# A change to a kernel

A Trainium2 kernel in raw Bass. Each change is traced through the code before it is run; then its result is given, and at the end why.

## The inputs

From the reference program:

~~~python
D_MODEL = 1024
BATCH = 1
SEQ = 1024
DEPTH = 1
DEC_BATCH = 8
DEC_SEQ = 8
PAST_LEN = 2048
PAGE_SIZE = 128
GLA_HEADS = 4
GLA_DK = 128
GLA_DV = 256
GLA_RANK = 16
GLA_TAU = 16.0
GLA_CHUNK = 64
SWA_HEADS = 16
SWA_KV_HEADS = 2
SWA_GROUP = SWA_HEADS // SWA_KV_HEADS
SWA_HEAD_DIM = 64
WINDOW = 128
SWA_BLOCK = WINDOW
PEER_HEADS = 8
PEER_NKEYS = 128
PEER_N_EXPERTS = PEER_NKEYS * PEER_NKEYS
PEER_QDIM = 256
PEER_HALF = PEER_QDIM // 2
PEER_TOPK = 16
PEER_BLOCK = 256
EPS = 1e-6
GLA_QK = GLA_HEADS * GLA_DK
GLA_V = GLA_HEADS * GLA_DV
SWA_Q = SWA_HEADS * SWA_HEAD_DIM
SWA_KV = SWA_KV_HEADS * SWA_HEAD_DIM
IN_SIZES = (GLA_QK, GLA_QK, GLA_V, GLA_V, GLA_RANK, SWA_Q, SWA_KV, SWA_KV, D_MODEL, D_MODEL)
IN_WIDTH = sum(IN_SIZES)
kernel_name = "gla_swa_sink_peer_hybrid_step"
_drawn_inputs = setup_inputs
def setup_inputs(seed: int = 0) -> dict:
    key = jax.random.key(seed)
    ks = jax.random.split(key, 24)
    f32 = jnp.float32
    nrm = lambda k, shp, s: jax.random.normal(k, shp, f32) * s
    win_buf = min(WINDOW, PAST_LEN)
    return {
        "x_prompt": nrm(ks[0], (BATCH, SEQ, D_MODEL), 1.0),
        "x_sample": nrm(ks[1], (DEC_BATCH, DEC_SEQ, D_MODEL), 1.0),
        "cache_win_k": nrm(ks[2], (DEPTH, DEC_BATCH, win_buf, SWA_KV_HEADS, SWA_HEAD_DIM), 1.0),
        "cache_win_v": nrm(ks[3], (DEPTH, DEC_BATCH, win_buf, SWA_KV_HEADS, SWA_HEAD_DIM), 1.0),
        "state_gla": nrm(ks[4], (DEPTH, DEC_BATCH, GLA_HEADS, GLA_DK, GLA_DV), 1.0),
        "norm_mix": 1.0 + nrm(ks[5], (DEPTH, D_MODEL), 0.02),
        "w_in": nrm(ks[6], (DEPTH, D_MODEL, IN_WIDTH), D_MODEL ** -0.5),
        "gla_w_decay": nrm(ks[7], (DEPTH, GLA_RANK, GLA_QK), GLA_RANK ** -0.5),
        "gla_b_decay": nrm(ks[8], (DEPTH, GLA_QK), 0.1),
        "gla_norm": 1.0 + nrm(ks[9], (DEPTH, GLA_DV), 0.02),
        "swa_sinks": nrm(ks[10], (DEPTH, SWA_HEADS), 0.5),
        "w_branch_a": nrm(ks[11], (DEPTH, GLA_V, D_MODEL), GLA_V ** -0.5),
        "w_branch_b": nrm(ks[12], (DEPTH, SWA_Q, D_MODEL), SWA_Q ** -0.5),
        "w_out": nrm(ks[13], (DEPTH, D_MODEL, D_MODEL), D_MODEL ** -0.5),
        "norm_ffn": 1.0 + nrm(ks[14], (DEPTH, D_MODEL), 0.02),
        "peer_w_q": nrm(ks[15], (DEPTH, D_MODEL, PEER_HEADS * PEER_QDIM), D_MODEL ** -0.5),
        "peer_keys1": nrm(ks[16], (DEPTH, PEER_HEADS, PEER_NKEYS, PEER_HALF), PEER_HALF ** -0.5),
        "peer_keys2": nrm(ks[17], (DEPTH, PEER_HEADS, PEER_NKEYS, PEER_HALF), PEER_HALF ** -0.5),
        "peer_u": nrm(ks[18], (DEPTH, PEER_N_EXPERTS, D_MODEL), D_MODEL ** -0.5),
        "peer_v": nrm(ks[19], (DEPTH, PEER_N_EXPERTS, D_MODEL), PEER_HEADS ** -0.5),
        "norm_final": 1.0 + nrm(ks[20], (D_MODEL,), 0.02),
    }
def setup_inputs(seed=0):
    import zlib
    import numpy as np
    out = dict(_drawn_inputs(seed))
    spreads = {}
    factors = {'gla_norm': 3.549, 'swa_sinks': 8.0, 'norm_final': 8.688, 'norm_ffn': 3.212}
    for name, (base, spread) in spreads.items():
        noise = np.random.default_rng([zlib.crc32(name.encode()), seed]).standard_normal(out[name].shape)
        drawn = base * np.exp(spread * noise) if base else spread * noise
        out[name] = __import__('jax').numpy.asarray(drawn.astype(out[name].dtype))
    for name, factor in factors.items():
        out[name] = (out[name] * factor).astype(out[name].dtype)
    return out
~~~

## The kernel

This version passes the check below. Parts that the changes do not touch are left out, as marked.

~~~python
import math
from contextlib import ExitStack
import concourse.bass as bass
from concourse import mybir
F32 = mybir.dt.float32
F32R = mybir.dt.float32r
U32 = mybir.dt.uint32
ALU = mybir.AluOpType
ACT = mybir.ActivationFunctionType
AX_X = mybir.AxisListType.X
P = 128
D = 1024
KT = D // P
SEQ = 1024
SEQS = 8
STEPS = 8
NSAMP = SEQS * STEPS
TOK = SEQ + NSAMP
TILES = SEQ // P
BANK = 512
GLA_HEADS, DK, DV, RANK = 4, 128, 256, 16
# ... lines 22 to 25 left out
SWA_HEADS, KV_HEADS, HD, WINDOW = 16, 2, 64, 128
GROUP = SWA_HEADS // KV_HEADS
MASKED = -1e30
HEADS, NKEYS, HALF, TOPK = 8, 128, 128, 16
# ... lines 30 to 32 left out
def wait(eng, sem, value):
    if not isinstance(value, int) or value > 0:
        eng.wait_ge(sem, value)
class Chain:
    def __init__(self, eng, sem):
        self.eng, self.sem, self.n = eng, sem, 0
# ... lines 39 to 53 left out
WIDTH = 2 * P
SMALL = RANK + 2 * KV_HEADS * HD
KV = KV_HEADS * HD
# ... lines 57 to 63 stand in the diff
BLOCK = 3 * P
class Span:
    def __init__(self, first, count, before, base, stretch):
        self.first, self.count = first, count
        self.n = count * P
        self.blocks = self.n // BLOCK
        self.index = before.index + 1 if before else 0
        self.item0 = before.item0 + before.items if before else 0
        self.tiles0 = before.tiles0 + before.count if before else 0
        self.blocks0 = before.blocks0 + before.blocks if before else 0
        self.base, self.stretch = base, stretch
        self.chunk_item, x = [0], 12.0
        self.item_x, self.item_us = [], []
# ... lines 77 to 83 left out
        self.decay_x = x + 2.0
        for kind in KINDS:
# ... lines 86 to 90 left out
        self.items = len(self.item_x)
        self.chunk_item.append(self.items)
        self.end_x = x
    def at(self, x):
        return self.base + self.stretch * x
    def end(self):
        return self.at(self.end_x + 4.0)
    def low_items(self):
        return range(self.count + self.blocks, self.count + 2 * self.blocks)
    def items_until(self, kind):
        return self.chunk_item[len(KINDS) - KINDS[::-1].index(kind) + 1]
    def last_item(self, c):
        return self.item0 + self.chunk_item[c + 1] - 1
def merged(*streams):
    waiting = []
    for n, stream in enumerate(streams):
        place = next(stream, None)
        if place is not None:
            waiting.append((place, n, stream))
    while waiting:
        first = min(waiting, key=lambda item: item[:2])
        waiting.remove(first)
        place = next(first[2], None)
        if place is not None:
            waiting.append((max(place, first[0]), first[1], first[2]))
GROUP_TILES = 3
FEED_TILES = ((0,), (1, 2), (3, 4, 5), (6, 7, 8))
# ... lines 118 to 121 left out
MIX_US = 80.0
SAMPLE_US = 150.0
# ... lines 124 to 132 stand in the diff
    U_RING, V_RING = 8, 8
    RING = 3
    BR_PIECES, WO_PIECES, WQ_PIECES = KT, D // WIDTH, HEADS
    PIECES = BR_PIECES + WO_PIECES + WQ_PIECES
    x_dram, u_dram, v_dram, y_dram = i_("x"), i_("u"), i_("v"), o_["y"]
    with ExitStack() as ctx:
        def sb(name, shape, dt=F32):
            return ctx.enter_context(nc.sbuf_tensor(name, shape, dt))
# ... lines 141 to 145 left out
        S = sb("S", [P, GLA_HEADS, DV])
        g_final = sb("e_g_final", [P, D])
        def shared(fill):
            room = Room()
# ... lines 150 to 166 stand in the diff
                r.w, r.wl = [], []
                for part in range(2):
                    with nc.sbuf_tensor(f"{tag}w{part}", [P, KT * SMALL], F32) as raw:
# ... lines 170 to 176 stand in the diff
        top_idx = sb("e_top_idx", [P, 2, TOPK], U32)
        top_idxf = sb("e_top_idxf", [P, 2, TOPK])
# ... lines 179 to 197 left out
        stat = sb("e_stat", [P, 8])
# ... lines 199 to 213 left out
        zw = sb("e_zw", [P, 2, QUAD, 32 * LANE + 31])
        hy = sb("e_hy", [P, D])
        yo = sb("e_yo", [P, D])
        v_ring = sb("e_v_rows", [P, V_RING, D])
        with nc.sbuf_tensor("m_low", [P, HOLD_AT], F32):
# ... lines 219 to 230 stand in the diff
            r.kk = sb("kk", [P, KV_HEADS, 2, P])
            r.vv = sb("vv", [P, 2, KV])
            r.mask = sb("mask", [P, 2, 2 * P])
# ... lines 234 to 241 stand in the diff
            r.kp = sb("kp", [P, 2, P])
            r.kpT = sb("kpT", [P, 2, P])
            r.scm = sb("scm", [P, 2, P])
            r.s = sb("s", [P, SWA_HEADS, 2 * P])
# ... lines 246 to 251 stand in the diff
            r.k = sb("n_k", [P, GLA_HEADS, N])
            r.b = sb("n_b", [P, GLA_HEADS, N])
            r.v = sb("n_v", [P, D])
            r.gate = sb("n_gate", [P, D])
            r.oa = sb("n_oa", [P, D])
            r.obT = sb("n_obT", [P, KT, N])
            r.stat = sb("n_stat", [P, 4, GLA_HEADS])
# ... lines 259 to 280 left out
            r.pT = sb("n_pT", [P, SEQS, P])
            r.pT_new = sb("n_pT_new", [STEPS, SEQS, P])
# ... lines 283 to 288 stand in the diff
            r.gates = sb("f_gates", [P, 2, 2, BLOCK])
            r.xn = sb("f_xn", [P, 2, D])
# ... lines 291 to 297 stand in the diff
        A.oaT, A.obT = M.oaT, M.obT
        stage_ps = pb("X", [P, 5 * BANK])
# ... lines 300 to 327 left out
        m_done = sem("j_m_done")
        staged = sem("j_staged")
        stored = [sem(f"j_stored{s}") for s in range(3)]
        z_done = sem("j_z_done")
# ... lines 332 to 342 stand in the diff
        gate_ready = sem("m_gate_ready")
# ... lines 344 to 351 left out
        rel_ready = sem("m_rel_ready")
        ex_done = sem("m_ex_done")
        kq_ready = sem("m_kq_ready")
        sc_done = sem("m_sc_done")
        kpT_ready = sem("m_kpT_ready")
        scm_ready = sem("m_scm_ready")
        su_done = sem("m_su_done")
# ... lines 359 to 462 left out
        def feed_of(t):
# ... lines 464 to 470 stand in the diff
            if t == 0:
                feed_at[0] = (max(place, early.end()) + 2.0, 0.95)
        feed_at[1] = (max(place, feed_at[0][0] + feed_us(0) * feed_at[0][1]) + 4.0, 1.05)
        place = feed_at[1][0] + (feed_us(1) + 6.0) * feed_at[1][1]
        for g in range(2, FEEDS):
            stretch = (1.05, 1.25)[g - 2]
            spans.append(Span(GROUP_TILES * (g - 1), GROUP_TILES, spans[-1], place, stretch))
            place = spans[-1].end() + 8.0
            for t in MIX_PHASES[g - 1]:
                mix_at[t] = (place, stretch)
                place += MIX_US * stretch
            if g == FEEDS - 1:
                sample_at = (place + 16.0, stretch)
# ... lines 484 to 490 stand in the diff
        def mix(t, x):
            base, stretch = mix_at[t]
            return base + stretch * x
        def sample(x):
            base, stretch = sample_at
            return base + stretch * x
# ... lines 497 to 503 left out
        for g in range(1, FEEDS):
            first = (FEED_TILES[g][0] * HEADS - 2) * TOPK
# ... lines 506 to 508 left out
        def at(t, h=0, k=0.0):
            if t < LAST:
                return at_slot((t * HEADS + h) * TOPK + k)
            if t == LAST:
                return at_slot(LAST * P + (h * (TOPK // 2) + k) * 1.5)
            return at_slot(LAST * P + P * 0.75 + (h * TOPK + k) * 0.5)
# ... lines 515 to 529 left out
        def held(g, kind, i):
            return kind in TOKEN_KINDS and g.first + i < LAST
        def held_by(t, kind):
            span = spans[t // GROUP_TILES]
            return span.item0 + span.items_until(kind)
# ... lines 535 to 540 stand in the diff
            return early_ps if g.index == 0 else late_ps
        def chunk_view(buffer, c):
            width = SMALL if c == 0 else WIDTH
# ... lines 544 to 548 left out
        def project_rows(sp, g, r):
            yield g.at(0.0)
            if g.index:
                after_feed(sp, g.index)
            sp.dma_start(r.g_mix[:, :], i_("g_mix").to_broadcast([P, D])).then_inc(j_consts, 16)
            sp.dma_start(r.w_decay[:, :], i_("w_decay")).then_inc(j_consts, 16)
            sp.dma_start(r.b_decay[:, :], i_("b_decay")).then_inc(j_consts, 16)
            for i in range(g.count):
                yield x_at(g, i - 2) + 4.5
                n = g.tiles0 + i
                wait(sp, j_turned, 2 * (n - 1))
                row = (g.first + i) * P
                sp.dma_start(r.x[:, i % 2, :], x_dram[row:row + P, :]).then_inc(x_in[i % 2], 16)
        def project_weights(sp, g, r):
            for c in range(CHUNKS):
                yield g.at(0.5) if c < 2 else g.at(g.item_x[g.chunk_item[c - 1] - 1] + 4.5)
                q = CHUNKS * g.index + c
                if c < 2 and g.index:
                    after_feed(sp, g.index)
                if c >= 2:
                    sp.wait_ge(m_done, g.last_item(c - 2) + 1)
                if c == 0:
                    sp.dma_start(r.w[q % 2][:, :], i_("w_small").rearrange("p k n -> p (k n)")).then_inc(w_in[q % 2], 16)
                else:
                    sp.dma_start(r.w[q % 2][:, 0:KT * WIDTH], i_("w_big")[c - 1]).then_inc(w_in[q % 2], 16)
        def project_out(sp, g, r):
            def put(n, dst, src):
                item = g.item0 + n
                sp.wait_ge(staged, item + 1)
                sp.dma_start(dst, src).then_inc(stored[item % 3], 16)
            def out_at(n):
                return g.at(g.item_x[n] + g.item_us[n] + 2.0)
            def stage(n, width):
                return r.stage[:, (g.item0 + n) % 3, 0:width]
            n = 0
            for i in range(g.count):
                yield out_at(n)
                row = (g.first + i) * P
                put(n, z_kv[row:row + P, :], stage(n, 2 * KV))
                n += 1
            for b in range(g.blocks):
                yield out_at(n)
                col = g.first * P + b * BLOCK
                put(n, z_kT[:, col:col + BLOCK], stage(n, BLOCK))
                n += 1
            n += g.blocks
            for c, kind in enumerate(KINDS):
                nth = c - KINDS.index(kind)
                if kind in TOKEN_KINDS:
                    col = TOKEN_KINDS[kind] + nth * WIDTH
                    for i in range(g.count):
                        yield out_at(n)
                        row = (g.first + i) * P
                        if not held(g, kind, i):
                            put(n, z_tok[row:row + P, col:col + WIDTH], stage(n, WIDTH))
                        n += 1
                else:
# ... lines 606 to 627 stand in the diff
                yield x_at(g, i) + 0.5
                act.wait_ge(x_in[i % 2], 16 * (x_loads(g, i) + 1))
                act.activation(r.junk[:, :], r.x[:, i % 2, :], ACT.Square, accum_out=r.stat[:, i, 0:1]).then_inc(j_sq, 1)
                yield x_at(g, i) + 1.5
                act.wait_ge(j_rt_in, n + 1)
                act.activation(r.stat[:, i, 2:3], r.stat[:, i, 1:2], ACT.Sqrt).then_inc(j_rt, 1)
# ... lines 634 to 661 left out
        def project_take(act, g, r):
            def take_at(n):
                return g.at(g.item_x[n] + g.item_us[n] + 0.5)
            def take(n, width, func, scale=1.0):
                item = g.item0 + n
                act.wait_ge(m_done, item + 1)
                wait(act, stored[item % 3], 16 * stores_before(item))
                act.activation(r.stage[:, item % 3, 0:width], ps_of(g)[item % 3][:, 0:width], func, scale=scale).then_inc(staged, 1)
# ... lines 670 to 678 left out
            for b in range(g.blocks):
                yield take_at(n)
                item = g.item0 + n
                act.wait_ge(m_done, item + 1)
                act.activation(r.low[:, b * BLOCK:(b + 1) * BLOCK], ps_of(g)[item % 3][0:RANK, 0:BLOCK], ACT.Copy).then_inc(staged, 1)
                n += 1
            for c, kind in enumerate(KINDS):
                func = {"gg": ACT.Silu, "ga": ACT.Sigmoid, "gb": ACT.Sigmoid}.get(kind, ACT.Copy)
                nth = c - KINDS.index(kind)
                for i in range(g.count if kind in TOKEN_KINDS else 2 * g.blocks):
                    yield take_at(n)
                    if held(g, kind, i):
                        item = g.item0 + n
# ... lines 692 to 706 stand in the diff
                act.wait_ge(abs_done, 3 * head + 2)
                act.activation(r.la, r.la, ACT.Ln, bias=1.0).then_inc(abs_done, 1)
        def project_norm_dve(dve, chain, g, r):
            for i in range(g.count):
# ... lines 711 to 713 left out
                dve.tensor_scalar(r.stat[:, i, 1:2], r.stat[:, i, 0:1], 1.0 / D, EPS, ALU.mult, ALU.add).then_inc(j_rt_in, 1)
# ... lines 715 to 717 left out
                if i == 0:
                    dve.wait_ge(j_consts, 48 * (g.index + 1))
                dve.scalar_tensor_tensor(out=r.x[:, i % 2, :], in0=r.x[:, i % 2, :], scalar=r.stat[:, i, 3:4],
                                         in1=r.g_mix[:, :], op0=ALU.mult, op1=ALU.mult).then_inc(j_xn, 1)
        def project_low_rows(dve, g, r):
            for i in range(g.count):
                n = g.tiles0 + i
                for c in range(2):
                    yield turn_at(g, i) + 1.5 + 0.8 * c
                    dve.wait_ge(xh_ready, 2 * n + c + 1)
                    cols = slice(i * P, (i + 1) * P)
# ... lines 729 to 738 left out
        def project_decay_dve(dve, chain, g, r):
            for j in range(GLA_HEADS):
                head = GLA_HEADS * g.index + j
                yield decay_at(g, j) + 1.5
                dve.wait_ge(j_consts, 48 * (g.index + 1))
                wait(dve, b_ready, head)
                for b in range(g.blocks):
                    dve.wait_ge(z_done, GLA_HEADS * g.blocks0 + g.blocks * j + b + 1)
                    dve.tensor_scalar(r.z[:, b * BLOCK:(b + 1) * BLOCK], z_ps[b][:, 0:BLOCK], r.b_decay[:, j:j + 1], None,
                                      ALU.add).then_inc(z_taken, 1)
                yield decay_at(g, j) + 6.0 * g.blocks * g.stretch
                dve.wait_ge(abs_done, 3 * (head + 1))
                chain.link(dve.scalar_tensor_tensor(out=r.z, in0=r.z, scalar=0.0, in1=r.la, op0=ALU.min, op1=ALU.subtract))
                yield decay_at(g, j) + 7.0 * g.blocks * g.stretch
                for i in range(g.count):
                    cols = slice(i * P, (i + 1) * P)
# ... lines 755 to 761 stand in the diff
                yield turn_at(g, i)
                pe.wait_ge(j_xn, n + 1)
# ... lines 764 to 769 left out
        def project_products(pe, g, r):
            def product(n, c, width, lhs, rhs, first, last_of_chunk):
                item, q = g.item0 + n, CHUNKS * g.index + c
                wait(pe, staged, item - 2)
                out = ps_of(g)[item % 3][:, 0:width]
                for k in range(KT):
# ... lines 776 to 780 left out
                    if k == KT - 1:
                        last.then_inc(m_done, 1)
# ... lines 783 to 816 left out
        def project_decay(pe, g, r):
            for j in range(GLA_HEADS):
                yield decay_at(g, j)
                pe.wait_ge(staged, g.item0 + g.count + 2 * g.blocks)
                pe.wait_ge(j_consts, 48 * (g.index + 1))
                pe.wait_ge(xl_ready, 2 * (g.tiles0 + g.count))
                for b in range(g.blocks):
                    done = GLA_HEADS * g.blocks0 + g.blocks * j + b
                    if j:
# ... lines 826 to 837 stand in the diff
            sp.dma_start(M.sq[:, :, :], z_feat[8:16, :, t * P:(t + 1) * P].rearrange("h p n -> p h n")).then_inc(swa_in, 16)
# ... lines 839 to 846 left out
        def mix_phase(t):
            return [n for n, tiles in enumerate(MIX_PHASES) if t in tiles][0]
        def mix_first(t):
            return t == MIX_PHASES[mix_phase(t)][0]
        def mix_last(t):
            return t == MIX_PHASES[mix_phase(t)][-1]
        def mix_loads(sp, t):
            if mix_first(t):
# ... lines 855 to 864 stand in the diff
                sp.dma_start(M.sinks[:, :], i_("sinks").to_broadcast([P, SWA_HEADS])).then_inc(m_consts, 16)
# ... lines 866 to 873 stand in the diff
                load_values(sp, t + 1)
        def group_place(t):
            g = feed_of(t)
            i = t - FEED_TILES[g][0]
            return g, i, slice(i * P, (i + 1) * P)
        def mix_out(sp, t):
            yield mix(t, 71.0)
            sp.wait_ge(oa_ready, t + 1)
            sp.dma_start(oa_rows[t], M.oa[:, :]).then_inc(oa_stored, 16)
            yield mix(t, 81.5)
            sp.wait_ge(obT_ready, 2 * (t + 1))
            sp.dma_start(ob_cols[t].rearrange("p (k n) -> p k n", k=KT), M.obT[:, t % GROUP_TILES, :, :]).then_inc(ob_stored, 16)
        def mix_copies(sp):
            yield mix(MIX_PHASES[-1][0], 30.0)
            for dst, src in ((o_["pk"], z_kv[SEQ - WINDOW:SEQ, 0:KV]), (o_["pv"], z_kv[SEQ - WINDOW:SEQ, KV:2 * KV])):
                sp.dma_start(dst, src).then_inc(out_copied, 16)
            for dst, src, new in ((o_["sk"], i_("cache_k_rows"), 0), (o_["sv"], i_("cache_v_rows"), KV)):
                sp.dma_start(dst[:, 0:WINDOW - STEPS, :], src[:, STEPS:WINDOW, :]).then_inc(out_copied, 16)
                sp.dma_start(dst[:, WINDOW - STEPS:WINDOW, :],
                             z_kv[SEQ:TOK, new:new + KV].rearrange("(b s) c -> b s c", s=STEPS)).then_inc(out_copied, 16)
            yield mix(TILES - 1, 68.0)
            sp.wait_ge(S_ready, GLA_HEADS * TILES)
            sp.dma_start(o_["ps"].rearrange("h d e -> d h e"), S[:, :, :]).then_inc(out_copied, 16)
# ... lines 897 to 908 left out
            return (ps_a, ps_c)[i % 2]
# ... lines 910 to 916 stand in the diff
            for j in range(SUBS):
                ref = M.b[:, s, h, j * SUB + SUB // 2:j * SUB + SUB // 2 + 1]
                act.activation(M.rel[:, h % 2, j, :], M.b[:, s, h, :], ACT.Exp, bias=ref, scale=-1.0)
            act.activation(M.qt[:, h % 2, :], M.qt[:, h % 2, :], ACT.Exp)
            act.activation(M.eb[:, h % 2, :], M.b[:, s, h, :], ACT.Exp)
            act.activation(M.kp[:, h % 2, :], M.b[:, s, h, :], ACT.Exp, bias=M.b[:, s, h, P - 1:P], scale=-1.0).then_inc(ex_done, 1)
        def norm_squares(act, r, t, n):
            for h in range(GLA_HEADS):
                if h == 0:
                    act.wait_ge(o_done, GLA_HEADS * (t + 1))
                act.activation(r.oa[0:n, h * DV:(h + 1) * DV], O[0:n, h * DV:(h + 1) * DV], ACT.Square,
                               accum_out=r.stat[0:n, 0, h:h + 1]).then_inc(m_sq, 1)
        def out_take(act, t, h):
            act.wait_ge(o_done, GLA_HEADS * t + h + 1)
            cols = slice(h * DV, (h + 1) * DV)
# ... lines 932 to 934 left out
            act.activation(M.squares[:, cols], out_of(h), ACT.Square, accum_out=M.stat[:, 0, h:h + 1]).then_inc(o_taken, 1)
        def norm_root(act, r, t, n):
            act.wait_ge(m_rt_in, t + 1)
            act.activation(r.stat[0:n, 2, :], r.stat[0:n, 1, :], ACT.Sqrt).then_inc(m_rt, 1)
# ... lines 939 to 978 left out
        def mix_turn_act(act, t):
            g, i, cols = group_place(t)
# ... lines 981 to 985 left out
        def mix_turn(pe, t):
            g, i, cols = group_place(t)
            for c in range(2):
# ... lines 989 to 991 left out
                for j in range(4):
                    k = 4 * c + j
                    last = pe.transpose(turn_ps(c)[:, j * P:(j + 1) * P], M.oa[:, k * P:(k + 1) * P], ident[:, :])
                last.then_inc(oa_turned, 1)
        def oa_left(eng, t):
            g, i, cols = group_place(t - 1)
            if kept(g):
                eng.wait_ge(oa_turned, 2 * t)
# ... lines 1000 to 1016 stand in the diff
            wait(dve, o_done, i - 1)
            chain.step(dve.scalar_tensor_tensor(out=M.qt[:, h % 2, :], in0=M.qt[:, h % 2, :], scalar=EXP_CLAMP,
                                                in1=M.q[:, s, h, :], op0=ALU.min, op1=ALU.mult))
            chain.step(dve.tensor_tensor(M.qb[:, h % 2, :], M.q[:, s, h, :], M.eb[:, h % 2, :], ALU.mult))
            dve.tensor_tensor(M.kp[:, h % 2, :], M.k[:, s, h, :], M.kp[:, h % 2, :], ALU.mult).then_inc(kq_ready, 1)
        def masked(dve, t, h):
            i = GLA_HEADS * t + h
            dve.wait_ge(sc_done, i + 1)
            dve.tensor_tensor(M.scm[:, h % 2, :], score_of(h), M.causal[:, :], ALU.mult).then_inc(scm_ready, 1)
        def advance(dve, t, h):
            i = GLA_HEADS * t + h
            dve.wait_ge(su_done, i + 1)
            dve.scalar_tensor_tensor(out=S[:, h, :], in0=S[:, h, :], scalar=M.eb[:, h % 2, P - 1:P],
                                     in1=update(h), op0=ALU.mult, op1=ALU.add).then_inc(S_ready, 1)
        def gate_of(r, t):
            return r.gate if t == TILES else hold[:, 1, t % GROUP_TILES, :]
        def gate_norm(dve, r, t, n):
            gate = gate_of(r, t)
            if t < TILES:
                dve.wait_ge(staged, held_by(t, "gg"))
# ... lines 1037 to 1047 left out
        def norm_out(dve, chain, r, t, n):
# ... lines 1049 to 1051 left out
            for h in range(GLA_HEADS):
                cols = slice(h * DV, (h + 1) * DV)
# ... lines 1054 to 1139 left out
        def gla_update(pe, t, h):
# ... lines 1141 to 1144 left out
            pe.matmul(update(h), M.kpT[:, h % 2, :], hold[:, 0, t % GROUP_TILES, h * DV:(h + 1) * DV], start=True, stop=True).then_inc(su_done, 1)
        def mix_pe(pe, t):
            for i in range(SWA_HEADS // 2):
# ... lines 1148 to 1156 left out
                for j in range(2):
# ... lines 1158 to 1160 left out
                    pe.matmul(score_pair(i, j), M.sq[half:half + HD, i, :],
                                     M.kk[half:half + HD, 2 * i // GROUP, :, :].rearrange("d a n -> d (a n)"),
                                     start=True, stop=True).then_inc(s_done, 1)
# ... lines 1164 to 1170 stand in the diff
                yield mix(t, (32.0, 41.0, 53.4, 59.6)[h])
                gla_out(pe, t, h)
# ... lines 1173 to 1208 left out
        def sample_loads(sp):
            r, cols = N_, slice(SEQ, TOK)
            yield sample(-4.0)
# ... lines 1212 to 1217 stand in the diff
            sp.dma_start(r.causal[:, :], i_("samp_causal")).then_inc(n_gla_ins, 16)
            sp.dma_start(r.seg_rows[:, :], i_("seg_rows")).then_inc(n_gla_ins, 16)
            sp.dma_start(r.v[0:NSAMP, :], z_tok[cols, 0:D]).then_inc(n_gla_ins, 16)
            for h in range(2):
                sp.dma_start(r.st[:, h, :, :], i_("state")[:, h, :, :].rearrange("b d e -> d b e")).then_inc(n_st_in, 16)
                sp.wait_ge(n_st_in, 16 * (h + 1))
            yield sample(6.0)
            for half in range(2):
                sp.dma_start(r.sq[:, half:SWA_HEADS:2, :],
                             z_feat[8:16, half * HD:(half + 1) * HD, cols].rearrange("c d n -> d c n")).then_inc(n_ins, 16)
            for g in range(KV_HEADS):
                sp.dma_start(r.kk[:, :, g, 0:WINDOW], i_("cache_kT")[:, :, g, :]).then_inc(n_ins, 16)
                sp.dma_start(r.kk[:, :, g, WINDOW:KEYS],
                             z_kT[g * HD:(g + 1) * HD, cols].rearrange("d (b s) -> d b s", s=STEPS)).then_inc(n_ins, 16)
            sp.dma_start(r.vv[:, :, :], i_("cache_v")).then_inc(n_ins, 16)
            sp.dma_start(r.v_new[:, :, :], z_kv[cols, KV:2 * KV].rearrange("(b s) c -> s b c", s=STEPS)).then_inc(n_ins, 16)
            sp.dma_start(r.mask[:, :], i_("samp_mask")).then_inc(n_ins, 16)
            sp.dma_start(r.sink[:, :], i_("sink_rows")).then_inc(n_ins, 16)
            sp.dma_start(r.gn[:, :], i_("gla_norm").to_broadcast([P, DV])).then_inc(n_ins, 16)
            sp.dma_start(r.gate[0:NSAMP, :], z_tok[cols, D:2 * D]).then_inc(vgate_in, 16)
        def sample_states(sp):
            r = N_
            for h in range(GLA_HEADS):
                yield sample(22.0 * h + 21.5)
                sp.wait_ge(S_ready, HEADS0 + SEQS * (h + 1))
                sp.dma_start(o_["ss"][:, h, :, :].rearrange("b d e -> d b e"), r.st[:, h % 2, :, :]).then_inc(n_st_out, 16)
                if h + 2 < GLA_HEADS:
                    yield sample(22.0 * h + 26.0)
                    sp.wait_ge(n_st_out, 16 * (h + 1))
                    sp.dma_start(r.st[:, h % 2, :, :], i_("state")[:, h + 2, :, :].rearrange("b d e -> d b e")).then_inc(n_st_in, 16)
            yield sample(98.0)
            sp.wait_ge(oa_ready, TILES + 1)
            for half in range(2):
                sp.dma_start(oa_rows[LAST, half * NSAMP:(half + 1) * NSAMP, :], r.oa[0:NSAMP, :]).then_inc(oa_stored, 16)
            yield sample(142.0)
            sp.wait_ge(obT_ready, 2 * TILES + 1)
            for half in range(2):
                sp.dma_start(ob_cols[LAST].rearrange("p (k n) -> p k n", k=KT)[:, :, half * NSAMP:(half + 1) * NSAMP],
                             r.obT[:, :, :]).then_inc(ob_stored, 16)
# ... lines 1257 to 1288 left out
        def sample_dve(dve, chain):
            r, N = N_, NSAMP
            def exponents(h):
                s = h % 2
                blocks = r.b[:, h, :].rearrange("p (s i) -> p s i", s=SEQS)
# ... lines 1294 to 1466 left out
        def first_keys(sp):
            yield keys_at(0)
            sp.dma_start(A.keys[:, :, :], i_("keys")).then_inc(f_consts, 16)
        def feed_gates(sp, g):
            for j in range(KT):
# ... lines 1472 to 1478 left out
                cols = slice(first_tile(g) * P, tiles_by(g) * P)
# ... lines 1480 to 1559 left out
        def feed_residual(dve, g):
            for c in range(WO_PIECES):
                for i in range(size(g)):
                    yield feed(g, wo_at(g, c, i) + 4.0)
                    item = WO_PIECES * first_tile(g) + size(g) * c + i
# ... lines 1565 to 1567 left out
                    cols = slice(c * WIDTH, (c + 1) * WIDTH)
# ... lines 1569 to 1582 left out
        def feed_turn(pe, g):
            for what in range(1 if kept(g) else 0, 2):
                for i in range(size(g)):
                    n, row = turns_before(g) + own_turns(g) * what + i, first_tile(g) + i
                    yield feed(g, norm_at(g, i) + 7.0 if what else oa_at(g, i))
                    if what:
                        pe.wait_ge(f_xn_ready, row + 1)
                        src = room(g).xn[:, row % 2, :]
                    else:
                        pe.wait_ge(oa_in[i % 2], 16 * (i // 2 + 1))
                        src = room(g).xn[:, i % 2, :]
# ... lines 1594 to 1603 left out
        def feed_branches(pe, g):
            slot = first_tile(g) % GROUP_TILES
            for j in range(KT):
                q, n = PIECES * g + j, KT * g + j
                for b in range(2):
# ... lines 1609 to 1623 left out
                    src = room(g).obT if b else room(g).oaT
# ... lines 1625 to 1629 left out
        def feed_out(pe, g):
            for c in range(WO_PIECES):
                for i in range(size(g)):
                    yield feed(g, wo_at(g, c, i))
                    item, q = WO_PIECES * first_tile(g) + size(g) * c + i, PIECES * g + BR_PIECES + c
# ... lines 1635 to 1686 left out
        for t in range(LAST + 1):
            for n in range(HEADS * slots(t)):
                place, count = at(t, n // slots(t), n % slots(t)), P * t + n
# ... lines 1690 to 1706 left out
        def score_loads(sp):
            for q in range(1, HEADS * (LAST + 1) // 2):
# ... lines 1709 to 1714 left out
                sp.dma_start(sc[:, q % 2, :, :].rearrange("p h n -> p (h n)"),
                             scores[t, :, h * 2 * NKEYS:(h + 2) * 2 * NKEYS]).then_inc(sc_in[q % 2], 16)
# ... lines 1717 to 1735 left out
                sp.dma_start(y_dram[t * P:t * P + n, :], yo[0:n, :]).then_inc(y_stored, 16)
        @block.sync
# ... lines 1738 to 1746 stand in the diff
            merged(*streams, score_loads(sp), expert_rows(sp), expert_out(sp))
            sp.wait_ge(out_copied, 16 * 7)
# ... lines 1749 to 1751 left out
        def _(pool):
# ... lines 1753 to 1763 left out
            def u_gather(t, h, k):
                count = P * t + h * slots(t) + k
                wait(pool, u_used, count - U_RING + 1)
                index = expert_pair[:, h, k:k + 1] if t == LAST else expert[:, t % 2, h, k:k + 1]
                pool.indirect_dma_start(u_ring[:, count % U_RING, :], None, u_dram,
                                        bass.IndirectOffsetOnAxis(ap=index, axis=0)).then_inc(u_got[count % U_RING], 16)
# ... lines 1770 to 1836 left out
        def _(act):
            act.wait_ge(made, 5)
            streams = []
# ... lines 1840 to 1996 left out
        def finish_dve(dve, chain):
            for t in range(LAST + 1):
# ... lines 1999 to 2002 left out
                for c in range(2):
                    cols = slice(c * BANK, (c + 1) * BANK)
# ... lines 2005 to 2019 left out
        def _(dve):
            chain, side = Chain(dve, vstep), Chain(dve, sstep)
            dve.wait_ge(made, 5)
            streams = []
# ... lines 2024 to 2046 left out
        def expert_sums(pe):
            for t in range(LAST + 1):
                lanes = tokens(t) // 32
                for c in range(32):
# ... lines 2051 to 2056 left out
                    first, hot_col = P * t + lanes * c, 32 * at_c + 31 - c
                    for half in range(2):
                        cols = slice(half * BANK, (half + 1) * BANK)
# ... lines 2060 to 2067 left out
        def _(pe):
            pe.wait_ge(made, 5)
            streams = []
# ... lines 2071 to 2080 left out
        def sem(name):
            if name not in named:
                named[name] = ctx.enter_context(nc.semaphore(name))
            return named[name]
        stages(nc, sem, i, o)
def stages(nc, sem, i, o):
    scratch = lambda name, shape: nc.dram_tensor(name, shape, F32, kind="Internal").ap()
    z_tok = scratch("z_tok", (ROWS, 2 * D))
    z_feat = scratch("z_feat", (32, P, ROWS))
    z_kv = scratch("z_kv", (ROWS, 2 * KV))
    z_kT = scratch("z_kT", (KV, ROWS))
    z_b = scratch("z_b", (GLA_HEADS, P, ROWS))
# ... lines 2093 to 2100 left out
def kernel(**inputs):
# ... lines 2102 to 2108 left out
    gq, gk, gv, gg, glr, sq, sk, ga, gb = 0, 512, 1024, 2048, 3072, 3088, 4112, 4368, 5392
# ... lines 2110 to 2117 left out
    first = np.concatenate([np.full((P, P), MASKED), window[:, P:]], 1)
    step = np.arange(P)[:, None] % STEPS
    late = np.arange(WINDOW + STEPS)[None, :]
# ... lines 2121 to 2159 left out
~~~

## The check

Each version is built for the chip and then run in the instruction-level simulator with its race detector on. The run must end, and the outputs must be finite and agree with the reference within bounds. A version can fail by a data race, a semaphore race, a deadlock, NaN or inf, wrong values, a read of memory that it has not written, or a refusal by the build. The simulator fills memory that was never written with NaN and refuses most reads of bytes that still belong to an earlier tile.

## Change 1, to the kernel above

~~~diff
--- before.py
+++ after.py
@@ -57,7 +57,7 @@
 LAST = TILES
 ROWS = (TILES + 1) * P
 SPLITS = 4
-KINDS = (["gq"] * 2 + ["gk"] * 2 + ["v"] * 4 + ["sq"] * 4 + ["gg"] * 4 + ["ga"] * 4 + ["gb"] * 4)
+KINDS = (["v"] * 4 + ["sq"] * 4 + ["gq"] * 2 + ["gk"] * 2 + ["gg"] * 4 + ["ga"] * 4 + ["gb"] * 4)
 TOKEN_KINDS = {"v": 0, "gg": D}
 FEATURE_KINDS = {"gq": 0, "gk": 4, "sq": 8, "ga": 16, "gb": 24}
 CHUNKS = 1 + len(KINDS)
@@ -124,9 +124,9 @@
 KEYS = WINDOW + STEPS
 PER_BANK = BANK // KEYS
 QUAD = P // 32
-LANE = 8
-PAD = 64
-HOLD_AT = 18200
+LANE = 4
+FRONT = 1168
+HOLD_AT = 19224
 FIRST_ROWS = (HEADS - 2) * TOPK
 def layer_stage(nc, sem, i_, o_, z_tok, z_feat, z_kv, z_kT, z_b, oa_rows, ob_cols, h_rows, xn_rows, scores):
     QSCALE = DK ** -0.5
@@ -150,17 +150,19 @@
             with ExitStack() as held:
                 fill(room, lambda name, shape, dt=F32: held.enter_context(nc.sbuf_tensor(name, shape, dt)))
             return room
-        def project_room(tag, n):
+        def project_room(tag, n, under_keys):
             def fill(r, sb):
+                r.stage = sb(tag + "stage", [P, 3, BLOCK])
+                r.b_decay = sb(tag + "b_decay", [P, GLA_HEADS])
+                r.stat = sb(tag + "stat", [P, n // P, 4])
+                r.g_mix = sb(tag + "g_mix", [P, D])
+                r.junk = sb(tag + "junk", [P, D], mybir.dt.bfloat16)
+                late = sb(tag + "late", [P, max(3 * n, 2 * D)])
+                r.w_decay = sb(tag + "w_decay", [RANK, GLA_HEADS * DK])
+                if under_keys:
+                    sb(tag + "spare", [P, DK * GLA_HEADS])
                 r.xh = sb(tag + "xh", [P, KT, n], F32R)
                 r.xl = sb(tag + "xl", [P, KT, n], F32R)
-                r.stage = sb(tag + "stage", [P, 3, BLOCK])
-                r.g_mix = sb(tag + "g_mix", [P, D])
-                r.junk = sb(tag + "junk", [P, D], mybir.dt.bfloat16)
-                r.w_decay = sb(tag + "w_decay", [RANK, GLA_HEADS * DK])
-                r.b_decay = sb(tag + "b_decay", [P, GLA_HEADS])
-                r.stat = sb(tag + "stat", [P, n // P, 4])
-                late = sb(tag + "late", [P, max(3 * n, 2 * D)])
                 r.x = late[:, 0:2 * D].rearrange("p (s n) -> p s n", s=2)
                 r.z, r.la, r.low = late[:, 0:n], late[:, n:2 * n], late[0:RANK, 2 * n:3 * n]
                 r.wh = sb(tag + "wh", [P, KT * SMALL], F32R)
@@ -170,7 +172,7 @@
                         r.w.append(raw)
                     r.wl.append(sb(f"{tag}wl{part}", [P, KT * SMALL], F32R))
             return shared(fill)
-        rooms = [project_room("ja_", BLOCK)]
+        rooms = [project_room("ja_", BLOCK, False)]
         u_ring = sb("e_u_rows", [P, U_RING, D])
         sc = sb("e_sc", [P, 2, 2, 2 * NKEYS])
         top_val = sb("e_top_val", [P, 2, TOPK])
@@ -219,12 +221,12 @@
             with nc.sbuf_tensor("m_hold", [P, 2, GROUP_TILES, D], F32) as raw:
                 hold = raw
         def mix_fill(r, sb):
-            sb("m_pad", [P, PAD])
+            sb("m_front", [P, FRONT])
             r.oaT = hold[:, 0, :, :].rearrange("p i (k n) -> p i k n", k=KT)
             r.obT = hold[:, 1, :, :].rearrange("p i (k n) -> p i k n", k=KT)
-            r.q = sb("q", [P, 2, GLA_HEADS, P])
-            r.k = sb("k", [P, 2, GLA_HEADS, P])
-            r.b = sb("b", [P, 2, GLA_HEADS, P])
+            r.b = sb("b", [P, GROUP_TILES, GLA_HEADS, P])
+            r.q = sb("q", [P, GROUP_TILES, GLA_HEADS, P])
+            r.k = sb("k", [P, GROUP_TILES, GLA_HEADS, P])
             r.stat = sb("p_stat", [P, 4, GLA_HEADS])
             r.gn = sb("gn", [P, DV])
             r.sq = sb("sq", [P, KT, P])
@@ -234,8 +236,6 @@
             r.causal = sb("causal", [P, P])
             r.sinks = sb("sinks", [P, SWA_HEADS])
             r.rel = sb("rel", [P, 2, SUBS, P])
-            r.squares = sb("squares", [P, D], mybir.dt.bfloat16)
-            r.oa = sb("oa", [P, D])
             r.qt = sb("qt", [P, 2, P])
             r.qb = sb("qb", [P, 2, P])
             r.eb = sb("eb", [P, 2, P])
@@ -246,6 +246,8 @@
             r.m = sb("m", [P, 4, SWA_HEADS])
             r.e_sum = sb("e_sum", [P, SWA_HEADS])
             r.pT = sb("pT", [P, 2, 4, P])
+            r.squares = sb("squares", [P, D], mybir.dt.bfloat16)
+            r.oa = sb("oa", [P, D])
         def sample_fill(r, sb):
             N = NSAMP
             r.q = sb("n_q", [P, GLA_HEADS, N])
@@ -283,6 +285,7 @@
         def feed_fill(r, sb):
             r.oaT = r.xnT = M.oaT
             r.obT = M.obT
+            r.s_sb = sb("f_s_sb", [P, 2, GROUP_TILES, 2 * NKEYS])
             r.ring = sb("f_ring", [P, RING, KT * WIDTH])
             r.mT = sb("f_mT", [P, KT, BLOCK])
             r.hs = hold[:, 1, :, :]
@@ -291,7 +294,6 @@
             r.g_ffn = sb("f_g_ffn", [P, D])
             r.keys = sb("f_keys", [P, 2 * HEADS, NKEYS])
             r.q_sb = sb("f_q_sb", [P, 2, BLOCK])
-            r.s_sb = sb("f_s_sb", [P, 2, GROUP_TILES, 2 * NKEYS])
             r.stat = sb("f_stat", [P, GROUP_TILES, 4])
         M, N_ = shared(mix_fill), shared(sample_fill)
         F = shared(feed_fill)
@@ -332,11 +334,10 @@
         z_taken = sem("j_z_taken")
         abs_done = sem("j_abs")
         b_ready = sem("j_b")
-        b_stored = sem("j_b_stored")
+        qkb_stored = sem("j_qkb_stored")
         m_consts = sem("m_consts")
         o_taken = sem("m_o_taken")
         zeroed = sem("m_zeroed")
-        gla_in = [sem(f"m_gla_in{s}") for s in range(2)]
         swa_in = sem("m_swa_in")
         vv_in = sem("m_vv_in")
         vgate_in = sem("m_vgate_in")
@@ -464,7 +465,7 @@
             return [g for g in range(FEEDS) if t in FEED_TILES[g]][0]
         mix_at, feed_at, spans = {}, {}, [Span(0, GROUP_TILES, None, 0.0, 1.0)]
         early = spans[0]
-        place = max(early.decay_x + 52.0, early.item_x[early.items_until("sq") - 1] + 14.0)
+        place = max(early.decay_x + 52.0, early.item_x[early.items_until("gk") - 1] + 14.0)
         for t, stretch in zip(MIX_PHASES[0], (1.3, 1.2, 1.05)):
             mix_at[t] = (place, stretch)
             place += MIX_US * stretch
@@ -484,7 +485,7 @@
                 place += 16.0 + SAMPLE_US * stretch
             feed_at[g] = (place + (4.0 if kept(g) else 10.0), stretch)
             place = feed_at[g][0] + (feed_us(g) + 6.0) * stretch
-        rooms += 2 * [project_room("jb_", BLOCK)]
+        rooms += 2 * [project_room("jb_", BLOCK, True)]
         def feed(g, x):
             base, stretch = feed_at[g]
             return base + stretch * x
@@ -535,6 +536,8 @@
         low_items = [span.item0 + n for span in spans for n in span.low_items()]
         low_items += [span.item0 + span.chunk_item[c] + i for span in spans for c, kind in enumerate(KINDS, 1)
                       for i in range(span.count) if held(span, kind, i)]
+        low_items += [span.item0 + span.chunk_item[c] + i for span in spans for c, kind in enumerate(KINDS, 1)
+                      for i in range(2 * span.blocks) if kind in ("gq", "gk")]
         def stores_before(item):
             return sum(1 for n in range(item % 3, item, 3) if n not in low_items)
         def ps_of(g):
@@ -606,22 +609,27 @@
                     for half in range(2):
                         for b in range(g.blocks):
                             yield out_at(n)
+                            if kind in ("gq", "gk"):
+                                n += 1
+                                continue
                             col = g.first * P + b * BLOCK
                             put(n, z_feat[FEATURE_KINDS[kind] + 2 * nth + half, :, col:col + BLOCK], stage(n, BLOCK))
                             n += 1
         def decay_at(g, j):
             return g.at(g.decay_x + 10.0 * g.blocks * j)
-        def project_decay_out(sp, g, r):
-            for j in range(GLA_HEADS):
-                yield decay_at(g, j) + 9.0 * g.blocks * g.stretch
-                sp.wait_ge(b_ready, GLA_HEADS * g.index + j + 1)
-                sp.dma_start(z_b[j, :, g.first * P:g.first * P + g.n], r.la).then_inc(b_stored, 16)
+        def sample_keys_out(sp):
+            g = spans[-1]
+            last = g.items_until("gk") - 1
+            yield g.at(g.item_x[last] + g.item_us[last] + 2.0)
+            sp.wait_ge(staged, g.item0 + last + 1)
+            sp.wait_ge(b_ready, GLA_HEADS * len(spans))
+            for dst, src in ((z_b[:, :, SEQ:TOK], M.b), (z_feat[4:8, :, SEQ:TOK], M.k), (z_feat[0:4, :, SEQ:TOK], M.q)):
+                sp.dma_start(dst.rearrange("h p n -> p h n"), src[:, LAST % GROUP_TILES, :, 0:NSAMP]).then_inc(qkb_stored, 16)
         def after_items(sp, g, n):
             for s in range(3):
                 sp.wait_ge(stored[s], 16 * stores_before(g.item0 + n + (s - g.item0 - n) % 3))
         def after_project(sp, g):
             after_items(sp, g, g.items)
-            sp.wait_ge(b_stored, 16 * GLA_HEADS * (g.index + 1))
         def project_norm_act(act, g, r):
             for i in range(g.count):
                 n = g.tiles0 + i
@@ -692,15 +700,23 @@
                         act.wait_ge(m_done, item + 1)
                         act.activation(hold[:, TOKEN_KINDS[kind] // D, i, nth * WIDTH:(nth + 1) * WIDTH],
                                        ps_of(g)[item % 3][:, 0:WIDTH], func).then_inc(staged, 1)
+                    elif kind in ("gq", "gk"):
+                        item, head = g.item0 + n, 2 * nth + i
+                        act.wait_ge(m_done, item + 1)
+                        if g.index:
+                            act.wait_ge(b_ready, GLA_HEADS * (g.index + 1))
+                        act.activation((M.q if kind == "gq" else M.k)[:, :, head, :],
+                                       ps_of(g)[item % 3][:, 0:BLOCK].rearrange("p (i n) -> p i n", i=GROUP_TILES), func,
+                                       scale=QSCALE if kind == "gq" else 1.0).then_inc(staged, 1)
                     else:
-                        take(n, WIDTH if kind in TOKEN_KINDS else BLOCK, func, QSCALE if kind == "gq" else 1.0)
+                        take(n, WIDTH if kind in TOKEN_KINDS else BLOCK, func)
                     n += 1
         def project_decay_act(act, g, r):
             for j in range(GLA_HEADS):
                 head = GLA_HEADS * g.index + j
                 yield decay_at(g, j) + 3.0 * g.blocks * g.stretch
                 act.wait_ge(z_taken, g.blocks * (j + 1) + GLA_HEADS * g.blocks0)
-                wait(act, b_stored, 16 * head)
+                wait(act, b_ready, head)
                 act.activation(r.la, r.z, ACT.Abs).then_inc(abs_done, 1)
                 act.wait_ge(abs_done, 3 * head + 1)
                 act.activation(r.la, r.la, ACT.Exp, scale=-1.0).then_inc(abs_done, 1)
@@ -755,7 +771,8 @@
                     kept = keep[:, 1 if g.first + i == LAST else 0, :]
                     chain.step(dve.tensor_tensor_scan(r.la[:, cols], kept, r.z[:, cols], 0.0, ALU.mult, ALU.add))
                 chain.settle()
-                dve.tensor_scalar(r.la, r.la, 1.0 / 16.0, None, ALU.mult).then_inc(b_ready, 1)
+                dve.tensor_scalar(M.b[:, :, j, :], r.la.rearrange("p (i n) -> p i n", i=GROUP_TILES), 1.0 / 16.0, None,
+                                  ALU.mult).then_inc(b_ready, 1)
         def project_turn(pe, g, r):
             for i in range(g.count):
                 n = g.tiles0 + i
@@ -826,12 +843,6 @@
                         pe.wait_ge(z_taken, done - g.blocks + 1)
                     pe.matmul(z_ps[b][:, 0:BLOCK], r.w_decay[:, j * DK:(j + 1) * DK], r.low[:, b * BLOCK:(b + 1) * BLOCK],
                               start=True, stop=True).then_inc(z_done, 1)
-        def load_gla(sp, t):
-            s = t % 2
-            wait(sp, su_done, GLA_HEADS * (t - 1))
-            cols = slice(t * P, (t + 1) * P)
-            for dst, src in ((M.b, z_b[:, :, cols]), (M.k, z_feat[4:8, :, cols]), (M.q, z_feat[0:4, :, cols])):
-                sp.dma_start(dst[:, s, :, :], src.rearrange("h p n -> p h n")).then_inc(gla_in[s], 16)
         def load_swa(sp, t):
             old, start_col, width = (1, 0, P) if t == 0 else (0, t * P - P, 2 * P)
             wait(sp, s_done, SWA_HEADS * t)
@@ -855,10 +866,8 @@
                 yield mix(t, -4.0)
                 if t == 0:
                     after_items(sp, early, early.items_until("sq"))
-                    sp.wait_ge(b_stored, 16 * GLA_HEADS)
                 else:
                     after_project(sp, spans[mix_phase(t)])
-                load_gla(sp, t)
                 load_swa(sp, t)
                 sp.dma_start(M.mask[:, :, :], i_("mask")).then_inc(m_consts, 16)
                 sp.dma_start(M.causal[:, :], i_("causal")).then_inc(m_consts, 16)
@@ -866,8 +875,6 @@
                 sp.dma_start(M.gn[:, :], i_("gla_norm").to_broadcast([P, DV])).then_inc(m_consts, 16)
                 load_values(sp, t)
             if not mix_last(t):
-                yield mix(t, 10.0)
-                load_gla(sp, t + 1)
                 yield mix(t, 24.0)
                 load_swa(sp, t + 1)
                 yield mix(t, 82.0)
@@ -910,7 +917,7 @@
         def exp_at(h):
             return (4.0, 7.0, 39.5, 47.8)[h]
         def gla_exp(act, t, h):
-            i, s = GLA_HEADS * t + h, t % 2
+            i, s = GLA_HEADS * t + h, t % GROUP_TILES
             act.wait_ge(rel_ready, i + 1)
             wait(act, o_done, i - 1)
             wait(act, sc_done, i - 1)
@@ -1000,17 +1007,19 @@
             else:
                 eng.wait_ge(oa_stored, 16 * (i + 1))
         def exponents(dve, chain, t, h):
-            i, s = GLA_HEADS * t + h, t % 2
+            i, s = GLA_HEADS * t + h, t % GROUP_TILES
             if h == 0:
-                dve.wait_ge(gla_in[s], 48 * (t // 2 + 1))
+                dve.wait_ge(b_ready, GLA_HEADS * (t // GROUP_TILES + 1))
             wait(dve, sc_done, i - 1)
             blocks = M.b[:, s, h, :].rearrange("p (j i) -> p j i", j=SUBS)
             view = M.qt[:, h % 2, :].rearrange("p (j i) -> p j i", j=SUBS)
             dve.tensor_tensor(view, blocks, blocks[:, :, SUB // 2:SUB // 2 + 1].to_broadcast([P, SUBS, SUB]),
                               ALU.subtract).then_inc(rel_ready, 1)
         def rescale(dve, chain, t, h):
-            i, s = GLA_HEADS * t + h, t % 2
+            i, s = GLA_HEADS * t + h, t % GROUP_TILES
             dve.wait_ge(ex_done, i + 1)
+            if h == 0:
+                dve.wait_ge(staged, held_by(t, "gk"))
             chain.step(dve.scalar_tensor_tensor(out=M.rel[:, h % 2, :, :], in0=M.rel[:, h % 2, :, :], scalar=EXP_CLAMP,
                                                 in1=M.k[:, s, h, :].unsqueeze(1).to_broadcast([P, SUBS, P]),
                                                 op0=ALU.min, op1=ALU.mult))
@@ -1164,7 +1173,6 @@
             for h in range(GLA_HEADS):
                 yield mix(t, (28.0, 36.8, 45.0, 56.6)[h])
                 if h == 0:
-                    pe.wait_ge(gla_in[t % 2], 48 * (t // 2 + 1))
                     pe.wait_ge(staged, held_by(t, "v"))
                     pe.wait_ge(s_taken, SWA_HEADS * (t + 1))
                 gla_scores(pe, t, h)
@@ -1212,6 +1220,7 @@
             sp.wait_ge(oa_stored, 16 * (TILES - FEED_TILES[KEPT][0]))
             sp.wait_ge(ob_stored, 16 * (TILES - FEED_TILES[KEPT][0]))
             sp.wait_ge(S_ready, HEADS0)
+            sp.wait_ge(qkb_stored, 48)
             for dst, src in ((r.b, z_b[:, :, cols]), (r.k, z_feat[4:8, :, cols]), (r.q, z_feat[0:4, :, cols])):
                 sp.dma_start(dst[:, :, :], src.rearrange("h p n -> p h n")).then_inc(n_gla_ins, 16)
             sp.dma_start(r.seg_cols[:, :, :], i_("seg_cols")).then_inc(n_gla_ins, 16)
@@ -1738,9 +1747,9 @@
         def _(sp):
             streams = []
             for g, r in zip(spans, rooms):
-                streams += [project_rows(sp, g, r), project_weights(sp, g, r), project_out(sp, g, r), project_decay_out(sp, g, r)]
+                streams += [project_rows(sp, g, r), project_weights(sp, g, r), project_out(sp, g, r)]
             streams += [mix_loads(sp, t) for t in range(TILES)] + [mix_out(sp, t) for t in range(TILES) if not kept(feed_of(t))]
-            streams += [mix_copies(sp), first_keys(sp), sample_loads(sp), sample_states(sp)]
+            streams += [sample_keys_out(sp), mix_copies(sp), first_keys(sp), sample_loads(sp), sample_states(sp)]
             for g in range(FEEDS):
                 streams += [feed_loads(sp, g), feed_gates(sp, g), feed_rows(sp, g), feed_pieces(sp, g),
                             feed_rows_out(sp, g), feed_scores_out(sp, g)]
~~~

### Trace

1. Hunks in order.
- KINDS: v and sq now precede gq and gk.
- LANE 8→4, PAD→FRONT=1168, HOLD_AT 18200→19224.
- `project_room`: reordered, with a `spare` for `jb_`.
- `mix_fill`: b, q, k become `[P, 3, 4, 128]` after `m_front`; squares and oa go last.
- `feed_fill`: `s_sb` goes first.
- Semaphores: `b_stored` and `gla_in` go; `qkb_stored` comes.
- Early mix place follows "gk".
- `low_items` gains the gq/gk items; `project_out` skips them.
- `project_decay_out` goes; `sample_keys_out` comes.
- ACT writes gq/gk into `M.q`/`M.k`; the decay `tensor_scalar` writes `M.b`.
- `load_gla` and its waits go; `exponents` waits `b_ready`, `rescale` waits `staged`.
- `sample_loads` waits `qkb_stored`.

2. Space, in fp32 words per partition.
- Room `jb_`: stage 1152, b_decay 4, stat 12 (1168); g_mix 1024 and bf16 junk 512 (2704); late 2048 (4752); w_decay 512 (5264); spare 512 (5776); xh and xl 3072 each (11920); wh 2176, two wl 4352: 18448.
- M: 1168+4608=5776; stat to sinks 2720 (8496); rel is 256·SUBS, and SUBS is not printed, so with 8 it is 2048 (10544); qt to scm 1536 (12080); s 4096, m and e_sum 80 (16256); pT 1024; squares 512; oa 1024: 18816.
- F: 1536+6144+3072+1536+2048+1024+2048+768+12=18188.
- All lie under 19224. zw falls from 2·4·287=2296 to 2·4·159=1272 words, which pays exactly the 1024 added to HOLD_AT. Other uses of LANE are in lines left out.

3. Aliases during spans 1 and 2, taking `jb_` and M to share a base. Counted without padding, `M.b` is 1168..2704, which is g_mix and junk. On that count `M.q` is 2704..4240, inside late. `M.k` is 4240..5776: the tail of late, w_decay and spare. xh begins at 5776. Padding of b_decay and stat would only push later room buffers up, so `M.k` cannot reach xh.

4. Does `M.b` overwrite a live buffer? g_mix is last read by DVE itself before `j_xn`. junk is written by ACT before `j_sq`. PE turns the rows after `j_xn`, and DVE then waits `z_done` before any decay output. b_decay sits at 1152, below FRONT, and la, z and low begin at 2704. `z_done` closes this.

5. Do `M.q` and `M.k` overwrite z, la, low or w_decay too soon? ACT does `act.wait_ge(b_ready, GLA_HEADS * (g.index + 1))` for index ≥ 1: 8, then 12. The last increment of a span follows the reading of la by DVE and all four `z_done` groups, so PE has finished with low and w_decay. Span 0 needs no such wait if `ja_` ends before M: it is 17936 words long and the printed buffers from u_ring to v_ring already exceed 20700.

6. Can that ACT wait deadlock? ACT must issue Abs, Exp and Ln of head 3 before the first gq take. Those sit at `decay_x + 30` plus about 3. Before gq come 4·3 v items and 4·2 sq items. Their `item_us` is left out, but each runs several passes of eight matmuls, so the new KINDS order appears to give the decay room. Nothing printed shows the opposite order.

7. The counters. blocks is 1, so each gq/gk chunk gives two items and `head = 2 * nth + i` covers 0..3 over two chunks. `project_out` steps n without a store and `low_items` excludes the same items, so `stores_before` agrees with `stored`. Each take still raises `staged` once. PSUM slots are still guarded by `wait(pe, staged, item - 2)`. `after_items` for "sq" now covers kv, kT, v and sq, which is all that the early `load_swa` and values need.

8. The la reuse: `wait(act, b_ready, head)` replaces the store wait. DVE is now the only final reader of la, and the increment is on that reading instruction. Closed.

9. The values: `M.q` carries QSCALE, `M.b` the 1/16. For t=0, 4 and 7 the slots are 0, 1 and 1, within the group's three. `rescale` waits `staged` through gk before k and q are read. `gla_exp` reads `M.b` after `rel_ready`, which follows DVE's `b_ready` wait.

10. Sample tile 8 is slot 2. `sample_keys_out` waits for gk and `b_ready` 12, then issues three DMAs, and the reader waits for all 48. The Trainium skill's DMA page says only the full count means that the data has landed; 48 is the full count. The DRAM read is ordered, and the N_ loads cannot overwrite the source early.

11. Removed waits. `gla_in` also carried `after_project` to DVE. For t=3, `exponents` waits `b_ready` ≥ 8, which DVE raised itself, and `sc_done` ≥ 11 from the old phase. It writes `M.qt`, at 10544 (SUBS 8) or 9520 (SUBS 4), inside xl (8848..11920). PE still reads xl for gg, ga and gb products. Is the write ordered after them? ACT is: its takes wait `m_done` on every item. For DVE, these two waits give no edge to the last gb product.

12. An edge could come earlier in DVE's order: a score or mask operation waiting `s_done` or `m_consts`, both issued behind `after_project`. The score loads stand at mix −4 and the first exp at 4.0, so a first score pair may precede `exponents`. The DVE mix stream is left out, so this stays open. At t=0 nothing aliases, and at t=4 and 5 the project is over.

13. Feed aliases. `s_sb` at 0..1536 covers stage and part of `M.b`. A later project begins after `after_feed` on its loads, and its x and weight loads carry that order on. oa and squares at the end meet F's keys tail, q_sb and stat rather than gates; the waits of the feed loads are left out.

14. Weighing. Layout, counters, scaling and DRAM order agree. The riskiest new access is DVE's write of `M.qt` at t=3 and 6 over xl, whose old order went with `gla_in`; a data race there is the main alternative. For the new `M.q`/`M.k` writes the closing line is `act.wait_ge(b_ready, GLA_HEADS * (g.index + 1))`. With no printed order proving the race, the forecast is a narrow pass.

Verdict before the run: it passes the check (chance of passing: 54 in 100).

### Result

The version failed with a data race.

~~~text
RaceCondition: Single-core race (core 0)
WRITE(qt) without proper synchronization with prior op READ(jb_xl) which is PE instruction #4200, but this WRITE is only synchronized with PE instructions through #4162.
Prior Instruction I-25782 :  PE Matmult out=[dt.float32@X_set+512:[[2560, 128], [1, 384]]] in=[dt.float32r@jb_xl_set+1536:[[3072, 128], [1, 384]], dt.float32r@jb_wh_set+1152:[[2176, 128], [1, 128]]] start_tensor_calc=False stop_tensor_calc=False tile_size=(128, 128) tile_position=(0, 0) 
Current Instruction I-15203 : DVE TensorTensor wait:S[m_sc_done]>=11 out=[dt.float32@qt_set:[[256, 128], [1, 128]]] in=[dt.float32@b_set:[[1536, 128], [1, 128]], dt.float32@b_set+8:[[1536, 128], [16, 8], [0, 16]]] op=AluOpType.subtract  update:S[m_rel_ready]++1
~~~

## Trying a fix

Step 11 found it. `m_sc_done` >= 11 is t=3, h=0; that `qt` write is ordered only through PE #4162, while #4200 still reads `jb_xl`. DVE needs the span's last `m_done` at t=3 and 6, placed in `exponents`, where `gla_in` was waited.

~~~diff
--- before.py
+++ after.py
@@ -1011,4 +1011,7 @@
             if h == 0:
                 dve.wait_ge(b_ready, GLA_HEADS * (t // GROUP_TILES + 1))
+                if t > 0 and mix_first(t):
+                    g = spans[mix_phase(t)]
+                    dve.wait_ge(m_done, g.item0 + g.items)
             wait(dve, sc_done, i - 1)
             blocks = M.b[:, s, h, :].rearrange("p (j i) -> p j i", j=SUBS)
~~~

The last `m_done` follows every product of the span, hence all PE reads of `jb_xl`, `jb_xh` and the weights, before DVE writes `M.qt`. The old `gla_in` wait already stood behind `after_project`, which needed those products, so a deadlock is unlikely. No space or count changes. The remaining risk is another race that this one hid, perhaps in the left-out feed or sample lines, now that `s_sb`, `oa` and `squares` lie elsewhere. Chance of passing: 77 in 100.

The patched version passed the check.

The run confirms that the added `m_done` wait cures the race with no deadlock; the version was not run on a chip. The wait holds DVE until the products of the span's last item are done, and it gives up no direct write into `M.q`, `M.k` or `M.b`. Each item's products should read `xl`, so the wait should add almost no excess order, but most of the loop that issues them is left out and this is inferred. `MIX_PHASES` is left out, so t=6 as the other tile is likely, and no run tested that wait alone.

## Why change 1 failed

The deciding rule is in the Trainium skill's overview: engines run in parallel, and unsynchronised access to one memory is a hazard. Before the change, `dve.wait_ge(gla_in[s], 48 * (t // 2 + 1))` kept DVE behind `load_gla`, `after_project`, the stores, `staged` and so the last `m_done`. `b_ready` is raised by DVE itself and carries none of that. A chip could compute wrong products (not run).

The trace in hindsight. Step 11 found the exact write, buffer and missing edge. Steps 12 and 14 went wrong by discounting it. Step 12 said that "a first score pair may precede `exponents`", assuming a DVE wait that nothing printed shows; the run shows that no wait before this write reaches the product. Step 14 then wanted "printed order proving the race", although a race needs only a missing order.

The printed code pointed the other way. `gla_in` was the wait at the head of `exponents`. `exp_at(0)` is 4.0, and `gla_exp` waits `rel_ready`, so `exponents` is likely placed early in the phase.

Step 11 left SUBS at 8 or 4. The message settles 8, and the overlap holds for both. The patched version passed with the layout and counters of the change untouched, so no second fault lay behind this one in the check.

To carry over. When a load is removed and its semaphore wait is dropped or replaced, above all by one that the waiting engine itself increments, list every earlier access the old wait covered, and check each buffer that the engine next reads or writes for a remaining edge to every conflicting access on the same bytes.
